# A change to a kernel

A Trainium2 kernel in Tile for eight cores. Each change is traced through the code before it is run; then its result is given, and at the end why.

## The inputs

From the reference program:

~~~python
D_MODEL = 1024
BATCH = 1
SEQ = 1024
DEPTH = 2
N_MIXERS = 2
N_CONV_LAYERS = (DEPTH + 1) // 2
N_GDN_LAYERS = DEPTH // 2
D_FF = 4 * D_MODEL
CONV_WIDTH = 31
GDN_HEADS = 8
GDN_HEAD_K = D_MODEL // GDN_HEADS
GDN_HEAD_V = D_MODEL // GDN_HEADS
GDN_KEY_DIM = GDN_HEADS * GDN_HEAD_K
GDN_VAL_DIM = GDN_HEADS * GDN_HEAD_V
GDN_QKV_DIM = 2 * GDN_KEY_DIM + GDN_VAL_DIM
GDN_IN_DIM = GDN_QKV_DIM + GDN_VAL_DIM + 2 * GDN_HEADS
SHORT_CONV_WIDTH = 4
CHUNK = 64
NORM_EPS = 1e-6
kernel_name = 'hybrid_conformer_conv_gated_deltanet_trunk'
~~~

The reference program's inputs, by name, type and shape, before any split over the cores:

~~~text
x: bfloat16 [1, 1024, 1024]
norm_mix_g: bfloat16 [2, 1024]
norm_ffn_g: bfloat16 [2, 1024]
final_norm_g: bfloat16 [1024]
cv_w_pw1: bfloat16 [1, 1024, 2048]
cv_b_pw1: bfloat16 [1, 2048]
cv_w_dw: bfloat16 [1, 31, 1024]
cv_b_dw: bfloat16 [1, 1024]
cv_ln_g: bfloat16 [1, 1024]
cv_ln_b: bfloat16 [1, 1024]
cv_w_pw2: bfloat16 [1, 1024, 1024]
cv_b_pw2: bfloat16 [1, 1024]
gdn_w_in: bfloat16 [1, 1024, 4112]
gdn_conv_w: bfloat16 [1, 4, 3072]
gdn_a_log: bfloat16 [1, 8]
gdn_dt_bias: bfloat16 [1, 8]
gdn_norm_g: bfloat16 [1, 128]
gdn_w_out: bfloat16 [1, 1024, 1024]
mlp_w1: bfloat16 [2, 1024, 4096]
mlp_w2: bfloat16 [2, 4096, 1024]
~~~

## The kernel

This version passes the check below.

~~~python
from concourse import mybir
import concourse.bass as bass
bf = mybir.dt.bfloat16
f32 = mybir.dt.float32
ACT = mybir.ActivationFunctionType
OP = mybir.AluOpType
G8 = [list(range(8))]
AC = ("core_a", "core_b", "hbm")
EPS = 1e-6
def input_shard_spec():
    return {
        "cv_w_dw": (None, None, AC),
        "cv_b_dw": (None, AC),
        "mlp_w1": (None, None, AC),
        "mlp_w2": (None, AC, None),
    }
def kernel(tc, ins, outs):
    nc = tc.nc
    out = outs[0]
    V, S, T, P = nc.vector, nc.scalar, nc.tensor, nc.gpsimd
    with tc.sbuf_pool(name="sb", bufs=1) as sb, tc.sbuf_pool(name="wk", bufs=2) as wk, \
            tc.psum_pool(name="ps", bufs=8) as pp, tc.manual_schedule(engines={mybir.EngineType.PE}):
        def bank(dt=f32, n=512):
            return pp.tile([128, n], dt, tag="b", name="bank")
        pid = nc.sync.partition_id()
        xt = sb.tile([128, 1024], bf, name="xt")
        for h in range(2):
            nc.sync.dma_start(out=xt[64 * h:64 * h + 64, :], in_=ins["x"][0][bass.ds(pid * 64 + h * 512, 64), :])
        wp1 = wk.tile([128, 8, 2, 128], bf, name="wp1", tag="zt")
        for j in range(2):
            nc.sync.dma_start(out=wp1[:, :, j, :], in_=ins["cv_w_pw1"][0][:, bass.ds(pid * 128 + j * 1024, 128)].rearrange("(k p) n -> p k n", p=128))
        NV = 103
        vr = sb.tile([NV, 128], bf, name="vr")
        def rows(q, r, n, ap):
            q.dma_start(out=vr[r:r + n, :], in_=ap)
        rows(S, 0, 16, ins["norm_mix_g"].rearrange("l (k p) -> (l k) p", p=128))
        rows(S, 71, 31, ins["cv_w_dw"][0])
        rows(S, 56, 1, ins["cv_b_dw"][:, :])
        for j in range(2):
            rows(nc.sync, 57 + j, 1, ins["cv_b_pw1"][:, bass.ds(pid * 128 + 1024 * j, 128)])
        rows(S, 16, 16, ins["norm_ffn_g"].rearrange("l (k p) -> (l k) p", p=128))
        rows(S, 32, 8, ins["cv_ln_g"][0].rearrange("(k p) -> k p", p=128))
        rows(S, 40, 8, ins["cv_ln_b"][0].rearrange("(k p) -> k p", p=128))
        rows(S, 48, 8, ins["cv_b_pw2"][0].rearrange("(k p) -> k p", p=128))
        for j in range(3):
            rows(nc.sync, 59 + 4 * j, 4, ins["gdn_conv_w"][0][:, bass.ds(pid * 128 + j * 1024, 128)])
        rows(S, 102, 1, ins["gdn_norm_g"][:, :])
        hp = sb.tile([128, 2], bf, name="hp")
        nc.sync.dma_start(out=hp[:, 0:1], in_=ins["gdn_dt_bias"][0][bass.ds(pid, 1)].partition_broadcast(128))
        nc.sync.dma_start(out=hp[:, 1:2], in_=ins["gdn_a_log"][0][bass.ds(pid, 1)].partition_broadcast(128))
        fg = sb.tile([128, 1024], bf, name="fg")
        nc.sync.dma_start(out=fg[:], in_=ins["final_norm_g"][:].partition_broadcast(128))
        idb = sb.tile([128, 128], bf, name="idb")
        idf = sb.tile([128, 128], f32, name="idf")
        for t in (idb, idf):
            P.memset(t[:], 0.0)
            P.affine_select(out=t[:], in_=t[:], pattern=[[-1, 128]], compare_op=OP.not_equal, fill=1.0, base=0, channel_multiplier=1)
        on1k = sb.tile([128, 128], bf, name="on1k")
        P.memset(on1k[:], 1.0 / 1024)
        on128 = sb.tile([128, 128], bf, name="on128")
        P.memset(on128[:], 1.0 / 128)
        ones = sb.tile([128, 128], bf, name="ones")
        P.memset(ones[:], 1.0)
        epst = sb.tile([128, 1], f32, name="epst")
        P.memset(epst[:], EPS)
        vc = sb.tile([128, NV], f32, name="vc")
        def bc(ap, shape):
            return ap.to_broadcast(shape)
        def fold(w, r, eng=V, after=None):
            for k in range(8):
                i = eng.tensor_scalar(out=w[:, k], in0=w[:, k], scalar1=vc[:, r + k:r + k + 1], scalar2=None, op0=OP.mult)
                if after is not None:
                    sched_after(i, after)
        last = [None]
        def SA(**kw):
            last[0] = S.activation(**kw)
            return last[0]
        def norm(hT, h, onesm, name):
            sq = wk.tile([128, 512], bf, name="nsq")
            SA(out=sq[:], in_=hT[:, h], func=ACT.Square)
            ps = bank()
            for k in range(8):
                T.matmul(ps[:, 0:64], lhsT=onesm[:], rhs=sq[:, k * 64:(k + 1) * 64], start=k == 0, stop=k == 7)
            sd = wk.tile([128, 64], f32, name="nsd")
            SA(out=sd[:], in_=ps[:, 0:64], func=ACT.Ln, bias=epst[:])
            rs = wk.tile([128, 64], f32, name="nrs")
            SA(out=rs[:], in_=sd[:], func=ACT.Exp, scale=-0.5)
            hn = wk.tile([128, 512], bf, name="nhn")
            V.tensor_tensor(out=hn[:].rearrange("p (k t) -> p k t", k=8), in0=hT[:, h].rearrange("p (k t) -> p k t", k=8),
                            in1=bc(rs[:].unsqueeze(1), [128, 8, 64]), op=OP.mult)
            return hn
        def allgather(src, h):
            dst = wk.tile([128, 8, 8, 64], bf, name=f"ag{h}", bufs=1)
            d = dst[:].rearrange("p r k t -> p r (k t)")
            with tc.collective(replica_groups=G8, shared_outs=[d], sems=1) as cc:
                inc = cc.remote_dma_broadcast_einops(d, src[:], remote_sem=cc.sems[0], repeat="R p f -> S p R f")
                cc.wait_inc(cc.sems[0], inc, acquire=[d])
            return dst
        def alltoall(src, dst):
            with tc.collective(replica_groups=G8, shared_outs=[dst], sems=1) as cc:
                inc = cc.remote_dma_broadcast_einops(dst, src, remote_sem=cc.sems[0], rearrange="R p S f -> S p R f")
                cc.wait_inc(cc.sems[0], inc, acquire=[dst])
        def new_h():
            return sb.tile([128, 2, 512], f32, name="hT", tag="hT", bufs=2)
        def sched_after(i, j):
            tc.add_manual_dep(i.ins, j.ins.name if hasattr(j, "ins") else j.name, mybir.DependencyInfo(mybir.DependencyClass.NoSync, mybir.DependencyReason.DATA), reason="order")
        gate = []
        def gated(d):
            tc.add_manual_dep(d.ins, gate[0].ins.name, mybir.DependencyInfo(mybir.DependencyClass.Sync, mybir.DependencyReason.DATA), reason="load after")
        def drain(*gens):
            for g in gens:
                for _ in g:
                    pass
        def weave(main, *fillers):
            fs = list(fillers)
            for n in main:
                for _ in range(n or 0):
                    while fs:
                        try:
                            next(fs[0])
                            break
                        except StopIteration:
                            fs.pop(0)
            return fs
        def preload(func=None):
            i = S.preload_act_table(func) if func else S.preload_act_table_set("natural_log_exp_and_others")
            if last[0] is not None:
                sched_after(i, last[0])
            last[0] = i
        preload()
        def warm(n):
            ps = bank()
            for _ in range(n):
                T.matmul(ps[:], lhsT=idb[:], rhs=xt[:, 0:512], start=True, stop=True)
        px = bank(bf, 1024)
        for k in range(8):
            T.transpose(px[:, k * 128:(k + 1) * 128], xt[:, k * 128:(k + 1) * 128], idb[:])
        h0 = new_h()
        for h, f in enumerate((V.tensor_copy, S.copy)):
            f(h0[:, h].rearrange("p (k t) -> p k t", k=8), px[:].rearrange("p (k h t) -> p h k t", k=8, h=2)[:, h])
        ub = sb.tile([128, 32 + 1024], bf, name="ub")
        V.memset(ub[:, 0:32], 0.0)
        ags = [allgather(norm(h0, h, on1k, "a"), h) for h in range(2)]
        pv = bank(bf, 1024)
        T.transpose(pv[:, 0:NV], vr[:], idb[0:NV, 0:NV])
        V.tensor_copy(vc[:], pv[:, 0:NV])
        fold(wp1, 0)
        dg = wk.tile([128, 31, 128], bf, name="dg", tag="rv", bufs=1)
        for k in range(31):
            V.tensor_scalar(out=dg[:, k, :], in0=idb[:], scalar1=vc[:, 71 + k:72 + k], scalar2=None, op0=OP.mult)
        preload(ACT.Sigmoid)
        warm(10)
        for h in range(2):
            ag = ags[h]
            pa, pg = bank(), bank()
            for j, ps in ((1, pg), (0, pa)):
                for k in range(8):
                    T.matmul(ps[:], lhsT=wp1[:, k, j, :], rhs=ag[:, :, k, :], start=k == 0, stop=k == 7)
            sg = wk.tile([128, 512], bf, name="sg", tag="rl")
            sgi = SA(out=sg[:], in_=pg[:], func=ACT.Sigmoid, bias=vc[:, 58:59])
            if h == 0:
                gate[:] = [sgi]
            V.scalar_tensor_tensor(out=ub[:, 32 + 512 * h:544 + 512 * h], in0=pa[:], scalar=vc[:, 57:58], in1=sg[:], op0=OP.add, op1=OP.mult)
        preload()
        wp2 = sb.tile([128, 8, 1024], bf, name="wp2", tag="wsq")
        gated(nc.sync.dma_start(out=wp2[:], in_=ins["cv_w_pw2"][0].rearrange("(k p) n -> p k n", p=128)))
        w1 = [sb.tile([128, 8, 512], bf, name="w1_0", tag="w1"), None]
        w2 = [sb.tile([128, 4, 1024], bf, name="w2_0", tag="w2"), None]
        def load_w1(l):
            gated(nc.sync.dma_start(out=w1[l][:], in_=ins["mlp_w1"][l].rearrange("(k p) n -> p k n", p=128)))
        def load_w2(l):
            gated(nc.sync.dma_start(out=w2[l][:], in_=ins["mlp_w2"][l].rearrange("(k p) n -> p k n", p=128)))
        h0b = new_h()
        V.tensor_tensor(out=h0b[:].rearrange("p h (k t) -> p h k t", k=8), in0=h0[:].rearrange("p h (k t) -> p h k t", k=8),
                        in1=bc(vc[:, 48:56].unsqueeze(1).unsqueeze(3), [128, 2, 8, 64]), op=OP.add)
        crs = [None, None]
        def conv(h):
            ps = bank()
            for k in range(31):
                T.matmul(ps[:], lhsT=dg[:, k, :], rhs=ub[:, 2 + k + 512 * h:514 + k + 512 * h], start=k == 0, stop=k == 30)
                if k % 4 == 3:
                    yield
            cs = wk.tile([128, 8, 64], bf, name="cs")
            SA(out=cs[:], in_=ps[:].rearrange("p (s t) -> p s t", s=8), func=ACT.Identity, bias=vc[:, 56:57])
            crs[h] = wk.tile([128, 8, 64], bf, name="cr")
            alltoall(cs[:], crs[h][:])
        tri = sb.tile([128, 128], f32, name="tri")
        onesf = sb.tile([128, 128], f32, name="onesf")
        mneg = sb.tile([128, 2, 128], bf, name="mneg")
        bd = sb.tile([128, 8, 128], bf, name="bd")
        nm = sb.tile([128, 7, 128], bf, name="nm")
        nm1T = sb.tile([128, 128], bf, name="nm1T")
        gd = sb.tile([128, 12, 128], bf, name="gd")
        Yall = sb.tile([128, 6, 4, 128], bf, name="Yall")
        dtb = sb.tile([128, 1], f32, name="dtb")
        lgb = sb.tile([128, 2, 8, 64], bf, name="lgb")
        nea = sb.tile([128, 1], f32, name="nea")
        def consts():
            gated(P.tensor_copy(lgb[:], bc(vc[:, 32:48].rearrange("p (w k) -> p w k", w=2).unsqueeze(3), [128, 2, 8, 64])))
            gated(P.memset(tri[:], 1.0))
            P.affine_select(out=tri[:], in_=tri[:], pattern=[[1, 128]], compare_op=OP.is_ge, fill=0.0, base=0, channel_multiplier=-1)
            gated(P.memset(onesf[:], 1.0))
            gated(P.memset(mneg[:], 0.0))
            for w in range(2):
                P.affine_select(out=mneg[:, w, :], in_=mneg[:, w, :], pattern=[[1, 128]], compare_op=OP.is_ge, fill=-1e30, base=w - 1, channel_multiplier=-1)
            gated(P.memset(bd[:], 1.0))
            for l in range(7):
                b = 1 << l
                v = bd[:, l, :].rearrange("p (c b) -> p c b", b=b)
                P.affine_select(out=v, in_=v, pattern=[[-b, 128 // b], [0, b]], compare_op=OP.is_ge, fill=0.0, base=0, channel_multiplier=1)
                P.affine_select(out=v, in_=v, pattern=[[b, 128 // b], [0, b]], compare_op=OP.is_ge, fill=0.0, base=b - 1, channel_multiplier=-1)
            V.tensor_tensor(out=nm[:], in0=bd[:, 0:7, :], in1=bd[:, 1:8, :], op=OP.subtract)
            P.affine_select(out=nm[:], in_=nm[:], pattern=[[0, 7], [-1, 128]], compare_op=OP.is_ge, fill=0.0, base=0, channel_multiplier=1)
            V.tensor_tensor(out=nm1T[:], in0=bd[:, 0, :], in1=bd[:, 1, :], op=OP.subtract)
            P.affine_select(out=nm1T[:], in_=nm1T[:], pattern=[[1, 128]], compare_op=OP.is_ge, fill=0.0, base=0, channel_multiplier=-1)
            for k in range(12):
                V.tensor_scalar(out=gd[:, k, :], in0=idb[:], scalar1=vc[:, 59 + k:60 + k], scalar2=None, op0=OP.mult)
            V.memset(Yall[:], 0.0)
            gated(V.tensor_copy(dtb[:], hp[:, 0:1]))
            gated(SA(out=nea[:], in_=hp[:, 1:2], func=ACT.Exp))
            V.tensor_scalar(out=nea[:], in0=nea[:], scalar1=-1.0, scalar2=None, op0=OP.mult)
        consts()
        drain(conv(0))
        sls = [None, None]
        wg = sb.tile([128, 8, 4, 128], bf, name="wg")
        wab = sb.tile([128, 8, 16], bf, name="wab")
        def ln_silu(h):
            cr = crs[h]
            pm = bank()
            for s in range(8):
                T.matmul(pm[:, 0:64], lhsT=on1k[:], rhs=cr[:, s, :], start=s == 0, stop=s == 7)
            xc = wk.tile([128, 8, 64], bf, name="xc")
            gate[:] = [V.tensor_tensor(out=xc[:], in0=cr[:], in1=bc(pm[:, 0:64].unsqueeze(1), [128, 8, 64]), op=OP.subtract)]
            sq = wk.tile([128, 8, 64], bf, name="lsq", tag="nsq")
            SA(out=sq[:], in_=xc[:], func=ACT.Square)
            yield 2
            pv2 = bank()
            for s in range(8):
                T.matmul(pv2[:, 0:64], lhsT=on1k[:], rhs=sq[:, s, :], start=s == 0, stop=s == 7)
            sd = wk.tile([128, 64], f32, name="lsd")
            SA(out=sd[:], in_=pv2[:, 0:64], func=ACT.Ln, bias=epst[:])
            rs = wk.tile([128, 64], f32, name="lrs")
            SA(out=rs[:], in_=sd[:], func=ACT.Exp, scale=-0.5)
            V.tensor_tensor(out=xc[:], in0=xc[:], in1=bc(rs[:].unsqueeze(1), [128, 8, 64]), op=OP.mult)
            preload(ACT.Silu)
            V.tensor_tensor(out=xc[:], in0=xc[:], in1=lgb[:, 0], op=OP.mult)
            V.tensor_tensor(out=xc[:], in0=xc[:], in1=lgb[:, 1], op=OP.add)
            sls[h] = wk.tile([128, 8, 64], bf, name="sl")
            SA(out=sls[h][:], in_=xc[:], func=ACT.Silu)
            preload()
            yield 9
        h1 = new_h()
        mags = [None, None]
        def square_mm(w, src, hin, hout, h):
            po = bank()
            for m in range(8):
                for s in range(8):
                    T.matmul(po[:, m * 64:(m + 1) * 64], lhsT=w[:, s, m * 128:(m + 1) * 128], rhs=src[:, s, :], start=s == 0, stop=s == 7)
                if m % 2:
                    yield
            V.tensor_tensor(out=hout[:, h], in0=po[:], in1=hin[:, h], op=OP.add)
            mags[h] = allgather(norm(hout, h, on1k, "m"), h)
            yield 3
        zts, sds, rvs = {}, {}, {}
        def up(l, h, ag):
            zts[h] = wk.tile([128, 4, 512], bf, name="zt")
            for m in range(4):
                ps = bank()
                for k in range(8):
                    T.matmul(ps[:], lhsT=w1[l][:, k, m * 128:(m + 1) * 128], rhs=ag[:, :, k, :], start=k == 0, stop=k == 7)
                    if k == 3:
                        yield
                r = wk.tile([128, 512], bf, name="rl")
                gate[:] = [SA(out=r[:], in_=ps[:], func=ACT.Relu)]
                V.tensor_tensor(out=zts[h][:, m, :], in0=r[:], in1=r[:], op=OP.mult)
                yield
        def down(l, h):
            sds[h] = wk.tile([128, 8, 8, 64], bf, name="sd", bufs=1)
            for m in range(8):
                ps = bank()
                for k in range(4):
                    T.matmul(ps[:], lhsT=w2[l][:, k, m * 128:(m + 1) * 128], rhs=zts[h][:, k, :], start=k == 0, stop=k == 3)
                (V.tensor_copy if m % 2 else S.copy)(sds[h][:, :, m, :], ps[:].rearrange("p (s t) -> p s t", s=8))
                yield
            rvs[h] = wk.tile([128, 8, 512], bf, name="rv", bufs=1)
            alltoall(sds[h][:].rearrange("p s m t -> p s (m t)"), rvs[h][:])
        def fold_in(hin, hout, h, after):
            ps = bank()
            for r in range(8):
                T.matmul(ps[:], lhsT=idb[:], rhs=rvs[h][:, r, :], start=r == 0, stop=r == 7)
            V.tensor_tensor(out=hout[:, h], in0=ps[:], in1=hin[:, h], op=OP.add)
            after(hout, h)
        def steps(g, n):
            for _ in range(n):
                next(g)
        cB = conv(1)
        for _ in range(4):
            next(cB)
        rest = weave(ln_silu(0), cB)
        load_w1(0)
        drain(*rest)
        drain(square_mm(wp2, sls[0], h0b, h1, 0))
        fold(w1[0], 16)
        drain(ln_silu(1))
        load_w2(0)
        uA = up(0, 0, mags[0])
        steps(uA, 3)
        drain(square_mm(wp2, sls[1], h0b, h1, 1))
        drain(uA)
        gags = [None, None]
        def after_mlp0(h2, h):
            gags[h] = allgather(norm(h2, h, on1k, "g"), h)
        for j in range(4):
            gated(nc.sync.dma_start(out=wg[:, :, j, :], in_=ins["gdn_w_in"][0][:, bass.ds(pid * 128 + j * 1024, 128)].rearrange("(k p) n -> p k n", p=128)))
        gated(nc.sync.dma_start(out=wab[:], in_=ins["gdn_w_in"][0][:, 4096:4112].rearrange("(k p) n -> p k n", p=128)))
        drain(down(0, 0))
        h2 = new_h()
        uB = up(0, 1, mags[1])
        steps(uB, 6)
        fold_in(h1, h2, 0, after_mlp0)
        drain(uB)
        fold(wg, 8)
        wa = sb.tile([128, 8, 2], bf, name="wa")
        vpid = V.partition_id()
        for w in range(2):
            V.tensor_tensor(out=wa[:, :, w:w + 1], in0=wab[:, :, bass.ds(vpid + 8 * w, 1)], in1=vc[:, 8:16].unsqueeze(2), op=OP.mult)
        drain(down(0, 1))
        pb = sb.tile([128, 3, 4 + 1024], bf, name="pb", tag="t6")
        V.memset(pb[:, :, 0:4], 0.0)
        wo = sb.tile([128, 8, 1024], bf, name="wo", tag="wsq")
        St = sb.tile([128, 8, 128], bf, name="St")
        def b1(ap, n=4):
            return bc(ap.unsqueeze(1), [128, n, 128])
        class Gdn:
            def __init__(s, c):
                s.c = c
                s.kq = None
            def tile(s, shape, dt, name, **kw):
                return wk.tile(shape, dt, name=name, **kw)
            def proj(s, js):
                ag = gags[s.c]
                for j in js:
                    ps = bank()
                    for k in range(8):
                        T.matmul(ps[:], lhsT=wg[:, k, j, :], rhs=ag[:, :, k, :], start=k == 0, stop=k == 7)
                        if k == 3:
                            yield
                    if j < 3:
                        V.tensor_copy(pb[:, j, 4 + 512 * s.c:516 + 512 * s.c], ps[:])
                    else:
                        s.zs = s.tile([128, 512], bf, "zs")
                        s.last = SA(out=s.zs[:], in_=ps[:], func=ACT.Silu)
                    yield
            def gates(s):
                ag = gags[s.c]
                pa = bank()
                for i in range(4):
                    for k in range(8):
                        for j in range(2):
                            T.matmul(pa[64 * j:64 * j + 64, 2 * i:2 * i + 2], lhsT=ag[:, 2 * i + j, k, :], rhs=wa[:, k, :], start=k == 0, stop=k == 7)
                    if i % 2:
                        yield
                pav = pa[:, 0:8].rearrange("p (i w) -> p w i", w=2)
                ga = s.tile([128, 2, 4], f32, "ga")
                V.tensor_scalar(out=ga[:, 0, :], in0=pav[:, 0, :], scalar1=dtb[:], scalar2=None, op0=OP.add)
                V.tensor_scalar(out=ga[:, 1, :], in0=pav[:, 1, :], scalar1=-1.0, scalar2=None, op0=OP.mult)
                gn = s.tile([128, 2, 4], f32, "gn")
                V.scalar_tensor_tensor(out=gn[:], in0=ga[:], scalar=-1.0, in1=ga[:], op0=OP.mult, op1=OP.min)
                SA(out=gn[:], in_=gn[:], func=ACT.Exp)
                SA(out=gn[:], in_=gn[:], func=ACT.Ln, bias=1.0)
                V.scalar_tensor_tensor(out=gn[:], in0=ga[:], scalar=0.0, in1=gn[:], op0=OP.max, op1=OP.add)
                gg = s.tile([128, 4], f32, "gg")
                V.tensor_scalar(out=gg[:], in0=gn[:, 0, :], scalar1=nea[:], scalar2=None, op0=OP.mult)
                s.lb = s.tile([128, 4], f32, "lb")
                V.tensor_scalar(out=s.lb[:], in0=gn[:, 1, :], scalar1=-1.0, scalar2=None, op0=OP.mult)
                yield
                pG = bank()
                T.matmul(pG[:, 0:4], lhsT=tri[:], rhs=gg[:], start=True, stop=True)
                T.matmul(pG[:, 4:8], lhsT=onesf[:], rhs=gg[:], start=True, stop=True, skip_group_check=True)
                s.G = s.tile([128, 2, 4], f32, "G")
                V.tensor_copy(s.G[:], pG[:, 0:8].rearrange("p (w i) -> p w i", w=2))
                yield
            def conv(s, js):
                c = s.c
                if s.kq is None:
                    s.kq = s.tile([128, 4, 2, 128], bf, "kq")
                    s.vt = s.tile([128, 4, 128], bf, "vt")
                for j in js:
                    dst = (s.kq[:, :, 1, :], s.kq[:, :, 0, :], s.vt[:])[j]
                    ps = bank()
                    for k in range(4):
                        T.matmul(ps[:], lhsT=gd[:, 4 * j + k, :], rhs=pb[:, j, 1 + k + 512 * c:1 + k + 512 * c + 512], start=k == 0, stop=k == 3)
                    s.last = SA(out=dst, in_=ps[:].rearrange("p (n t) -> p n t", n=4), func=ACT.Silu)
                    yield
            def prep(s):
                kq = s.kq
                s.sk = s.tile([128, 4, 2, 128], bf, "sk", bufs=1)
                V.tensor_tensor(out=s.sk[:], in0=kq[:], in1=kq[:], op=OP.mult)
                s.pkk = bank()
                for n in range(4):
                    T.matmul(s.pkk[:, 128 * n:128 * n + 128], lhsT=kq[:, n, 0, :], rhs=kq[:, n, 0, :], start=True, stop=True)
                yield 1
                pc = bank()
                for n in range(4):
                    for w in range(2):
                        T.matmul(pc[:, 2 * n + w:2 * n + w + 1], lhsT=s.sk[:, n, w, :], rhs=ones[:, 0:1], start=True, stop=True)
                lr = s.tile([128, 4, 2], f32, "lr")
                SA(out=lr[:], in_=pc[:, 0:8].rearrange("p (n w) -> p n w", w=2), func=ACT.Ln, bias=epst[:])
                Gc, Gl, lb = s.G[:, 0, :], s.G[:, 1, :], s.lb[:]
                s.ck = ck = s.tile([128, 4], f32, "ck")
                V.scalar_tensor_tensor(out=ck[:], in0=lr[:, :, 0], scalar=-0.5, in1=Gc, op0=OP.mult, op1=OP.subtract)
                rk = s.tile([128, 4, 4], f32, "rk")
                s.rq = rq = s.tile([128, 4], f32, "rq")
                tmp = s.tile([128, 4], f32, "tmp")
                V.tensor_tensor(out=tmp[:], in0=Gc, in1=lb, op=OP.add)
                V.scalar_tensor_tensor(out=rk[:, 0, :], in0=lr[:, :, 0], scalar=-0.5, in1=tmp[:], op0=OP.mult, op1=OP.add)
                V.scalar_tensor_tensor(out=rq[:], in0=lr[:, :, 1], scalar=-0.5, in1=Gc, op0=OP.mult, op1=OP.add)
                V.tensor_scalar(out=rq[:], in0=rq[:], scalar1=-2.4260151319598084, scalar2=None, op0=OP.add)
                P.tensor_copy(rk[:, 1, :], lb)
                P.tensor_tensor(out=rk[:, 2, :], in0=Gl, in1=ck[:], op=OP.add)
                P.tensor_copy(rk[:, 3, :], Gl)
                yield 2
                pk = bank()
                for n in range(4):
                    T.matmul(pk[:, 128 * n:128 * n + 128], lhsT=bc(rk[:, 0, n:n + 1], [128, 128]), rhs=idf[:], start=n == 0, stop=False, skip_group_check=True)
                T.matmul(pk[:], lhsT=idb[:], rhs=b1(mneg[:, 0, :]), start=False, stop=True, skip_group_check=True)
                Ek = s.tile([128, 4, 128], f32, "Ek", bufs=1)
                for n in range(4):
                    SA(out=Ek[:, n, :], in_=pk[:, 128 * n:128 * n + 128], func=ACT.Exp, bias=ck[:, n:n + 1])
                s.MT = s.tile([128, 4, 128], bf, "MT")
                V.tensor_tensor(out=s.MT[:], in0=s.pkk[:].rearrange("p (n t) -> p n t", n=4), in1=Ek[:], op=OP.mult)
                s.X = s.tile([128, 4, 128], bf, "X")
                s.XT = s.tile([128, 4, 128], bf, "XT")
                V.tensor_tensor(out=s.XT[:], in0=s.MT[:], in1=b1(nm1T[:]), op=OP.mult)
                V.tensor_tensor(out=s.XT[:], in0=s.XT[:], in1=b1(idb[:]), op=OP.add)
                yield 3
                pt = bank(bf, 1024)
                for n in range(4):
                    T.transpose(pt[:, 128 * n:128 * n + 128], s.XT[:, n, :], idb[:])
                S.copy(s.X[:], pt[:, 0:512].rearrange("p (n t) -> p n t", n=4))
                s.ex = s.tile([128, 4, 4], f32, "ex")
                SA(out=s.ex[:], in_=rk[:], func=ACT.Exp)
                yield 1
            def prep2(s):
                kq, ex = s.kq, s.ex
                s.TQ = s.tile([128, 4, 2, 128], bf, "TQ")
                s.VK = s.tile([128, 4, 2, 128], bf, "VK")
                s.DQ = s.tile([128, 4, 2, 128], f32, "DQ", bufs=1)
                pt = bank(bf, 1024)
                for n in range(4):
                    T.transpose(pt[:, 128 * n:128 * n + 128], s.vt[:, n, :], idb[:])
                    T.transpose(pt[:, 512 + 128 * n:512 + 128 * n + 128], kq[:, n, 0, :], idb[:])
                def e4(i):
                    return bc(ex[:, i, :].unsqueeze(2), [128, 4, 128])
                pv_, pk_ = (pt[:, 512 * i:512 * i + 512].rearrange("p (n t) -> p n t", n=4) for i in range(2))
                V.tensor_tensor(out=s.VK[:, :, 0, :], in0=pv_, in1=e4(1), op=OP.mult)
                V.tensor_tensor(out=s.VK[:, :, 1, :], in0=pk_, in1=e4(0), op=OP.mult)
                V.tensor_tensor(out=s.TQ[:, :, 1, :], in0=pk_, in1=e4(2), op=OP.mult)
                yield
                pqk = bank()
                for n in range(4):
                    T.matmul(pqk[:, 128 * n:128 * n + 128], lhsT=kq[:, n, 0, :], rhs=kq[:, n, 1, :], start=True, stop=True)
                pq = bank()
                for n in range(4):
                    T.matmul(pq[:, 128 * n:128 * n + 128], lhsT=bc(s.rq[:, n:n + 1], [128, 128]), rhs=idf[:], start=n == 0, stop=False, skip_group_check=True)
                er = s.tile([128, 4, 128], f32, "er")
                SA(out=er[:], in_=pq[:].rearrange("p (n t) -> p n t", n=4), func=ACT.Exp)
                V.tensor_tensor(out=s.DQ[:, :, 0, :], in0=kq[:, :, 1, :], in1=er[:], op=OP.mult)
                yield
                T.matmul(pq[:], lhsT=idb[:], rhs=b1(mneg[:, 1, :]), start=False, stop=True, skip_group_check=True)
                Eq = s.tile([128, 4, 128], f32, "Eq", bufs=1)
                for n in range(4):
                    SA(out=Eq[:, n, :], in_=pq[:, 128 * n:128 * n + 128], func=ACT.Exp, bias=s.ck[:, n:n + 1])
                V.tensor_tensor(out=s.TQ[:, :, 0, :], in0=pqk[:].rearrange("p (n t) -> p n t", n=4), in1=Eq[:], op=OP.mult)
                P.tensor_tensor(out=s.DQ[:, :, 1, :], in0=b1(idf[:]), in1=e4(3), op=OP.mult)
                yield
            def inv(s):
                X, XT, MT = s.X, s.XT, s.MT
                for l in range(1, 7):
                    b = 1 << l
                    def half(ap, w):
                        return ap.rearrange("p n (q w b) -> p n q w b", w=2, b=b)[:, :, :, w, :]
                    def packed(ap):
                        return ap[:, 0:256].rearrange("p (n q b) -> p n q b", n=4, b=b)
                    Y = Yall[:, l - 1]
                    p1 = bank()
                    for i in range(4):
                        T.matmul(packed(p1)[:, i], lhsT=MT[:, i, :], rhs=half(X[:], 0)[:, i], start=True, stop=True)
                    V.tensor_tensor(out=half(Y, 0), in0=packed(p1), in1=bc(half(nm[:, l, :].unsqueeze(1), 0), [128, 4, 64 // b, b]), op=OP.mult)
                    yield 1
                    if l < 6:
                        p2 = bank()
                        for i in range(4):
                            T.matmul(packed(p2)[:, i], lhsT=XT[:, i, :], rhs=half(Y, 0)[:, i], start=True, stop=False)
                            T.matmul(packed(p2)[:, i], lhsT=idb[:], rhs=half(X[:], 0)[:, i], start=False, stop=True)
                    p3 = bank()
                    for i in range(4):
                        T.matmul(packed(p3)[:, i], lhsT=Y[:, i, :], rhs=half(XT[:], 1)[:, i], start=True, stop=True)
                    V.tensor_tensor(out=half(XT[:], 1), in0=packed(p3), in1=half(XT[:], 1), op=OP.add)
                    if l < 6:
                        S.copy(half(X[:], 0), packed(p2))
                    yield 1
            def post(s):
                s.UW = s.tile([128, 4, 2, 128], bf, "UW")
                s.QP = s.tile([128, 4, 2, 128], bf, "QP")
                s.BB = s.tile([128, 4, 128], f32, "BB")
                UW, QP, BB = s.UW, s.QP, s.BB
                def w2v(ps):
                    return ps[:].rearrange("p (n w t) -> p n w t", n=2, w=2)
                for g in range(2):
                    ps = bank()
                    for i in range(2):
                        n = 2 * g + i
                        T.matmul(ps[:, 256 * i:256 * i + 256], lhsT=s.XT[:, n, :], rhs=s.VK[:, n, :, :], start=True, stop=True)
                    (S.copy if g else V.tensor_copy)(UW[:, 2 * g:2 * g + 2], w2v(ps))
                yield 1
                pbb = bank()
                for g in range(2):
                    ps = bank()
                    for i in range(2):
                        n = 2 * g + i
                        T.matmul(ps[:, 256 * i:256 * i + 256], lhsT=UW[:, n, 1, :], rhs=s.TQ[:, n, :, :], start=True, stop=True)
                    V.tensor_tensor(out=QP[:, 2 * g:2 * g + 2], in0=s.DQ[:, 2 * g:2 * g + 2], in1=w2v(ps), op=OP.subtract)
                    for i in range(2):
                        n = 2 * g + i
                        T.matmul(pbb[:, 128 * n:128 * n + 128], lhsT=s.TQ[:, n, 1, :], rhs=UW[:, n, 0, :], start=True, stop=True, skip_group_check=True)
                S.copy(BB[:], pbb[:].rearrange("p (n t) -> p n t", n=4))
                yield 1
            def scan(s):
                for i in range(4):
                    n = 4 * s.c + i
                    if n == 7:
                        break
                    if n == 0:
                        V.tensor_copy(St[:, 1, :], s.BB[:, 0, :])
                        continue
                    ps = bank()
                    T.matmul(ps[:, 0:128], lhsT=s.QP[:, i, 1, :], rhs=St[:, n, :], start=True, stop=True)
                    V.tensor_tensor(out=St[:, n + 1, :], in0=ps[:, 0:128], in1=s.BB[:, i, :], op=OP.add)
                    yield 1
            def out(s):
                po = bank()
                for i in range(4):
                    n = 4 * s.c + i
                    T.matmul(po[:, 128 * i:128 * i + 128], lhsT=s.UW[:, i, 0, :], rhs=s.TQ[:, i, 0, :], start=True, stop=n == 0, skip_group_check=True)
                    if n:
                        T.matmul(po[:, 128 * i:128 * i + 128], lhsT=St[:, n, :], rhs=s.QP[:, i, 0, :], start=False, stop=True, skip_group_check=True)
                sq = wk.tile([128, 512], bf, name="osq", tag="nsq")
                SA(out=sq[:], in_=po[:], func=ACT.Square)
                yield 1
                ps = bank()
                T.matmul(ps[:], lhsT=on128[:], rhs=sq[:], start=True, stop=True)
                sd = s.tile([128, 512], f32, "osd")
                SA(out=sd[:], in_=ps[:], func=ACT.Ln, bias=epst[:])
                SA(out=sd[:], in_=sd[:], func=ACT.Exp, scale=-0.5)
                V.tensor_tensor(out=sd[:], in0=po[:], in1=sd[:], op=OP.mult)
                ys = s.tile([128, 8, 64], bf, "ys")
                s.lastv = V.scalar_tensor_tensor(out=ys[:].rearrange("p s t -> p (s t)"), in0=sd[:], scalar=vc[:, 102:103], in1=s.zs[:], op0=OP.mult, op1=OP.mult)
                s.yr = s.tile([128, 8, 64], bf, "yr")
                alltoall(ys[:], s.yr[:])
                yield 3
        A, B = Gdn(0), Gdn(1)
        def chain(*gens):
            for g in gens:
                yield from g
        def silus(g, js, z):
            preload(ACT.Silu)
            yield from g.conv(js)
            if z:
                yield from g.proj((3,))
            g.last = last[0]
            preload()
        drain(A.proj((1, 0)), A.gates())
        fold_in(h1, h2, 1, after_mlp0)
        drain(A.proj((2,)), silus(A, (1, 0, 2), True))
        gate[:] = [A.last]
        for m in range(2):
            gated(nc.sync.dma_start(out=wo[:, :, 512 * m:512 * m + 512], in_=ins["gdn_w_out"][0][:, 512 * m:512 * m + 512].rearrange("(k p) n -> p k n", p=128)))
        w1[1] = sb.tile([128, 8, 512], bf, name="w1_1", tag="w1")
        w2[1] = sb.tile([128, 4, 1024], bf, name="w2_1", tag="w2")
        load_w1(1)
        load_w2(1)
        f = weave(A.prep(), B.proj((1, 0, 2)), B.gates(), A.prep2(), silus(B, (1, 0, 2), True))
        f = weave(A.inv(), *f)
        h3 = new_h()
        f = weave(chain(A.post(), A.scan(), A.out()), *f, B.prep(), B.inv())
        fold(w1[1], 24, after=A.lastv)
        f = weave(chain(*f), square_mm(wo, A.yr, h2, h3, 0), B.prep2())
        drain(*f)
        uA, dA = up(1, 0, mags[0]), down(1, 0)
        f = weave(chain(B.post(), B.scan(), B.out()), uA, dA)
        if uA in f:
            f.remove(uA)
            drain(uA)
        steps(dA, 4)
        drain(square_mm(wo, B.yr, h2, h3, 1))
        drain(dA)
        ov = out[0].rearrange("(h r p) f -> h p r f", p=64, h=2)
        fin = sb.tile([64, 2, 1024], bf, name="fin")
        def after_mlp1(h4, h):
            hn = norm(h4, h, on1k, "f")
            pt = bank(bf, 1024)
            for k in range(8):
                T.transpose(pt[0:64, 128 * k:128 * k + 128], hn[:, k * 64:(k + 1) * 64], idb[:])
            V.tensor_tensor(out=fin[:, h], in0=pt[0:64, :], in1=fg[0:64, :], op=OP.mult)
            og = sb.tile([64, 8, 1024], bf, name="og", tag="wsq")
            with tc.collective(replica_groups=G8, shared_outs=[og[:]], sems=1) as cc:
                inc = cc.remote_dma_broadcast_einops(og[:], fin[:, h], remote_sem=cc.sems[0], repeat="R p f -> S p R f")
                cc.wait_inc(cc.sems[0], inc, acquire=[og[:]])
            nc.sync.dma_start(out=ov[h], in_=og[:])
        h4 = new_h()
        uB = up(1, 1, mags[1])
        steps(uB, 6)
        fold_in(h3, h4, 0, after_mlp1)
        drain(uB, down(1, 1))
        fold_in(h3, h4, 1, after_mlp1)
~~~

## The check

Each version is built for the chip and then run in the instruction-level simulator with its race detector on. The run must end, and the outputs must be finite and agree with the reference within bounds. A version can fail by a data race, a semaphore race, a deadlock, NaN or inf, wrong values, a read of memory that it has not written, or a refusal by the build. The simulator fills memory that was never written with NaN and refuses most reads of bytes that still belong to an earlier tile. Tile gives a tile its slot at its first write; tiles of one tag take their slots in the order in which the code first writes them, while other ready work may be reordered; a deadlock over slots is found when the kernel is built.

## Change 1, to the kernel above

~~~diff
--- before.py
+++ after.py
@@ -274,16 +274,20 @@
                 gate[:] = [SA(out=r[:], in_=ps[:], func=ACT.Relu)]
                 V.tensor_tensor(out=zts[h][:, m, :], in0=r[:], in1=r[:], op=OP.mult)
                 yield
-        def down(l, h):
-            sds[h] = wk.tile([128, 8, 8, 64], bf, name="sd", bufs=1)
+        def down(l, h, split=1):
+            w = 8 // split
+            sds[h] = wk.tile([128, split, 8, w, 64], bf, name="sd", bufs=1)
+            rvs[h] = wk.tile([128, split, 8, 64 * w], bf, name="rv", bufs=1)
             for m in range(8):
                 ps = bank()
                 for k in range(4):
                     T.matmul(ps[:], lhsT=w2[l][:, k, m * 128:(m + 1) * 128], rhs=zts[h][:, k, :], start=k == 0, stop=k == 3)
-                (V.tensor_copy if m % 2 else S.copy)(sds[h][:, :, m, :], ps[:].rearrange("p (s t) -> p s t", s=8))
+                (V.tensor_copy if m % 2 else S.copy)(sds[h][:, m // w, :, m % w, :], ps[:].rearrange("p (s t) -> p s t", s=8))
+                if m % w == w - 1:
+                    g = m // w
+                    alltoall(sds[h][:, g].rearrange("p s m t -> p s (m t)"), rvs[h][:, g])
                 yield
-            rvs[h] = wk.tile([128, 8, 512], bf, name="rv", bufs=1)
-            alltoall(sds[h][:].rearrange("p s m t -> p s (m t)"), rvs[h][:])
+            rvs[h] = [rvs[h][:, g] for g in range(split)] if split > 1 else rvs[h][:, 0]
         def fold_in(hin, hout, h, after):
             ps = bank()
             for r in range(8):
@@ -419,6 +423,8 @@
                 P.tensor_copy(rk[:, 1, :], lb)
                 P.tensor_tensor(out=rk[:, 2, :], in0=Gl, in1=ck[:], op=OP.add)
                 P.tensor_copy(rk[:, 3, :], Gl)
+                s.ex = s.tile([128, 4, 4], f32, "ex")
+                SA(out=s.ex[:], in_=rk[:], func=ACT.Exp)
                 yield 2
                 pk = bank()
                 for n in range(4):
@@ -438,8 +444,6 @@
                 for n in range(4):
                     T.transpose(pt[:, 128 * n:128 * n + 128], s.XT[:, n, :], idb[:])
                 S.copy(s.X[:], pt[:, 0:512].rearrange("p (n t) -> p n t", n=4))
-                s.ex = s.tile([128, 4, 4], f32, "ex")
-                SA(out=s.ex[:], in_=rk[:], func=ACT.Exp)
                 yield 1
             def prep2(s):
                 kq, ex = s.kq, s.ex
@@ -570,9 +574,10 @@
                 yield from g.proj((3,))
             g.last = last[0]
             preload()
-        drain(A.proj((1, 0)), A.gates())
-        fold_in(h1, h2, 1, after_mlp0)
-        drain(A.proj((2,)), silus(A, (1, 0, 2), True))
+        def sumB():
+            fold_in(h1, h2, 1, after_mlp0)
+            yield
+        drain(A.proj((1, 0, 2)), silus(A, (1, 0, 2), True), A.gates())
         gate[:] = [A.last]
         for m in range(2):
             gated(nc.sync.dma_start(out=wo[:, :, 512 * m:512 * m + 512], in_=ins["gdn_w_out"][0][:, 512 * m:512 * m + 512].rearrange("(k p) n -> p k n", p=128)))
@@ -580,7 +585,7 @@
         w2[1] = sb.tile([128, 4, 1024], bf, name="w2_1", tag="w2")
         load_w1(1)
         load_w2(1)
-        f = weave(A.prep(), B.proj((1, 0, 2)), B.gates(), A.prep2(), silus(B, (1, 0, 2), True))
+        f = weave(A.prep(), sumB(), A.prep2(), B.proj((1, 0, 2)), B.gates(), silus(B, (1, 0, 2), True))
         f = weave(A.inv(), *f)
         h3 = new_h()
         f = weave(chain(A.post(), A.scan(), A.out()), *f, B.prep(), B.inv())
@@ -597,20 +602,35 @@
         drain(dA)
         ov = out[0].rearrange("(h r p) f -> h p r f", p=64, h=2)
         fin = sb.tile([64, 2, 1024], bf, name="fin")
-        def after_mlp1(h4, h):
-            hn = norm(h4, h, on1k, "f")
+        def finish(h, pieces):
+            hb = wk.tile([128, 512], bf, name="hb", tag="nhn")
+            sq = wk.tile([128, 512], bf, name="fsq", tag="nsq")
+            ps = bank()
+            n = 512 // len(pieces)
             pt = bank(bf, 1024)
+            for g, rv in enumerate(pieces):
+                c = slice(n * g, n * g + n)
+                for r in range(8):
+                    T.matmul(ps[:, c], lhsT=idb[:], rhs=rv[:, r, :], start=r == 0, stop=r == 7, skip_group_check=True)
+                V.tensor_tensor(out=hb[:, c], in0=ps[:, c], in1=h3[:, h, c], op=OP.add)
+                SA(out=sq[:, c], in_=hb[:, c], func=ACT.Square)
             for k in range(8):
-                T.transpose(pt[0:64, 128 * k:128 * k + 128], hn[:, k * 64:(k + 1) * 64], idb[:])
-            V.tensor_tensor(out=fin[:, h], in0=pt[0:64, :], in1=fg[0:64, :], op=OP.mult)
+                T.transpose(pt[0:64, 128 * k:128 * k + 128], hb[:, k * 64:(k + 1) * 64], idb[:])
+            pm = bank()
+            for k in range(8):
+                T.matmul(pm[0:64, 0:1], lhsT=sq[:, k * 64:(k + 1) * 64], rhs=on1k[:, 0:1], start=k == 0, stop=k == 7)
+            rs = wk.tile([64, 1], f32, name="frs")
+            SA(out=rs[:], in_=pm[0:64, 0:1], func=ACT.Ln, bias=epst[0:64])
+            SA(out=rs[:], in_=rs[:], func=ACT.Exp, scale=-0.5)
+            V.scalar_tensor_tensor(out=fin[:, h], in0=pt[0:64, :], scalar=rs[:], in1=fg[0:64, :], op0=OP.mult, op1=OP.mult)
             og = sb.tile([64, 8, 1024], bf, name="og", tag="wsq")
             with tc.collective(replica_groups=G8, shared_outs=[og[:]], sems=1) as cc:
                 inc = cc.remote_dma_broadcast_einops(og[:], fin[:, h], remote_sem=cc.sems[0], repeat="R p f -> S p R f")
                 cc.wait_inc(cc.sems[0], inc, acquire=[og[:]])
             nc.sync.dma_start(out=ov[h], in_=og[:])
-        h4 = new_h()
         uB = up(1, 1, mags[1])
         steps(uB, 6)
-        fold_in(h3, h4, 0, after_mlp1)
-        drain(uB, down(1, 1))
-        fold_in(h3, h4, 1, after_mlp1)
+        finish(0, [rvs[0]])
+        drain(uB, down(1, 1, 2))
+        warm(6)
+        finish(1, rvs[1])
~~~

### Trace

1. The hunks, in order.
- `down` gains `split`: `sds[h]` becomes [128, split, 8, w, 64] (tag `sd`) and `rvs[h]` [128, split, 8, 64*w] (tag `rv`). One `alltoall` is issued per group of w blocks, and `rvs[h]` ends as an AP or a list of APs.
- `s.ex` moves from the fourth segment of `prep` to its second.
- The fold of layer 0, half 1, moves into generator `sumB`; `A.gates()` follows the Silu work.
- The first GDN weave becomes prep, sumB, prep2, B.proj, B.gates, silus(B).
- `after_mlp1` and `h4` become `finish`, using tags `nhn`, `nsq`, a new `frs` and three banks. The last `down` uses split 2, followed by `warm(6)`.

2. `down` with split=1. w = 8, so m // 8 = 0 and m % 8 = m, and `sds[h][:, 0, :, m, :]` has shape [128, 8, 64], as before. At m = 7, `m % w == w - 1` is true, so one exchange of [128, 8, 512] goes out before the last yield. The final line turns `rvs[h]` into an AP only when the generator is exhausted. `drain` exhausts it for both layer 0 halves, and `drain(dA)` does so for layer 1 half 0. `fold_in` then indexes `rvs[h][:, r, :]` as [128, 512].

3. `down` with split=2. w = 4. m = 0 writes `[:, 0, :, 0, :]`. m = 3 writes `[:, 0, :, 3, :]` and sends g = 0. m = 4 writes `[:, 1, :, 0, :]` and m = 7 sends g = 1. Does the write at m = 4 hit bytes that the first exchange still reads? Group 0 covers elements 0..2047 of a partition and group 1 covers 2048..4095, so they are disjoint. Each source merges to [128, 8, 256] and the destination `rvs[h][:, g]` is also [128, 8, 256], matching "R p S f -> S p R f". `shared_outs=[dst]` now receives a slice of a tile; each call opens its own `tc.collective` with `sems=1`.

4. Slots of `rv` and `sd`, one buffer each. Bytes per partition are 8192 for either split, and `dg` in the same tag needs 7936. First writes run: dg, layer 0 half 0, layer 0 half 1, layer 1 half 0, layer 1 half 1. Does any first write precede the last reader of its predecessor in PE order? Layer 0 half 1 is read by `sumB`, which runs in the first weave, long before `dA`. Layer 1 half 0 is read by `finish(0, [rvs[0]])`, which stands before `down(1, 1, 2)`. No cycle arises there. Calling `tile()` earlier inside `down` takes no slot.

5. `A.gates` after `silus`. It reads `gags[0]`, `wa`, `dtb` and `nea`, all written earlier. `s.G` and `s.lb` are first read in the second segment of `prep`, after the drain. `g.last = last[0]` is captured before the closing `preload()`, so `gate[:] = [A.last]` names the zs Silu. Gates now follow the Ln/Exp preload.

6. The weave, by hand. `A.prep` yields 1, 2, 3, 1.
- First yield: `sumB` runs, setting `h2[:, 1]` and `gags[1]`.
- Yield 2: `sumB` stops and is popped; `A.prep2` takes two steps. It reads `s.ex`, `s.rq` and `s.ck`. Is `s.ex` there? `SA(out=s.ex[:], in_=rk[:], func=ACT.Exp)` now precedes `yield 2`, after all four rows of rk are written (one V line, three P lines). `s.vt` and `s.kq` come from A.conv.
- Yield 3: prep2's third step, then two steps of B.proj, whose `ag = gags[s.c]` runs after sumB.
- Last yield: a third B.proj step.

Left over are 3 proj, 4 gate and 5 silu steps, 12 in all; `A.inv` offers 6 × 2 = 12. The tail of `silus(B)` (its preload) runs as the next weave starts, before `B.prep`. So B.kq, B.G and B.lb exist by then.

7. Banks in that weave. With PE in program order, could eight be held by tiles whose release needs later PE work? `pkk` lives from segment 1 to the MT product in segment 3, and `pqk` and `pq` from prep2's second step to its third. `pk` lies in segment 3. The fold, norm, `pc` and `pt` banks are freed by V or ACT without later PE work. At most four depend on later PE instructions.

8. `hT` with two slots: h0, h0b, h1, h2, h3. h3 needs h1's slot, whose last reader is the add in `sumB`; h3's first write is in `square_mm(wo, ...)`, later. `ag1`: `gags[1]` replaces `mags[1]`, already consumed by `drain(uB)`; the next writer follows B's projections. Dropping h4 removes one user.

9. `finish`, sums. For half 1, n = 256: piece 0 fills columns 0..255 and piece 1 columns 256..511. Column 256g is block m = 4g, so `h3[:, h, c]` lines up. Does the second `start` destroy the first sum? The Trainium skill's PSUM page says first_mm clears written-bits over the bank, not data, and group 0 is complete by then, so its values stand. V reads columns 0..255 of the bank that PE writes next; Tile serializes two engines on one bank, so the collision is closed. `hb` and `sq` are written over both halves before the transposes and the `pm` matmuls read all of them.

10. `finish`, normalization. `pm[0:64, 0:1]` sums eight products of sq [128, 64] transposed by a column of 1/1024, giving the mean square of each token over 1024 channels. Ln with `epst[0:64]`, then Exp of -0.5 times it, gives the reciprocal root, one value per partition. `pt[0:64, :]` holds tokens on partitions and channels k*128+p on columns, so the per-partition scalar is right and `fg` multiplies channels. Rounding before rather than after scaling costs about the same in bf16.

11. `finish`, legality. The last V instruction has one PSUM tensor, `pt`; `fg` and `rs` are in SBUF starting at partition 0. Transposes keep bf16 in and out. The 64-partition Ln reads fp32 PSUM. `hb` and `fsq` match the 1024-byte slots of `nhn` and `nsq`; `frs` adds a few bytes.

12. `warm(6)` reads `idb` and `xt`, whose tags are not reused, into a fresh bank that nobody reads, as `warm(10)` did. `og` takes `wsq` after wo's last matmul, and the second after the first store.

13. Weighing. No step left a fault open. The riskiest new access is the pair of exchanges into halves of one `rv` tile; `rvs[h][:, g]` keeps them disjoint, and `finish(1, rvs[1])` reads each half after its own `wait_inc(..., acquire=[dst])`. The remaining doubt is how the collective treats a partial tile. The forecast is that the version passes.

Verdict before the run: it passes the check (chance of passing: 86 in 100).

### Result

The version passed the check.

## Why change 1 passed

A near version read memory that it had not written, or went out of bounds:

~~~text
concourse.bass_interp.WorkerFailure: Worker process crashed during simulation: 1 (exit code 1), 2 (exit code 1), 3 (exit code 1), 4 (exit code 1), 5 (exit code 1), 6 (exit code 1), 7 (exit code 1), 8 (exit code 1)
Worker 1 raised RuntimeError: Attempt to read data for sbuf tensor ex_1179 (id: 120) accessed memory that's uninitialized
(The other workers' errors are in this exception's `raised`, and on stderr.)
~~~

From that version to this one:

~~~diff
--- before.py
+++ after.py
@@ -425,4 +425,5 @@
                 P.tensor_copy(rk[:, 3, :], Gl)
                 s.ex = s.tile([128, 4, 4], f32, "ex")
+                SA(out=s.ex[:], in_=rk[:], func=ACT.Exp)
                 yield 2
                 pk = bank()
@@ -435,5 +436,4 @@
                 s.MT = s.tile([128, 4, 128], bf, "MT")
                 V.tensor_tensor(out=s.MT[:], in0=s.pkk[:].rearrange("p (n t) -> p n t", n=4), in1=Ek[:], op=OP.mult)
-                SA(out=s.ex[:], in_=rk[:], func=ACT.Exp)
                 s.X = s.tile([128, 4, 128], bf, "X")
                 s.XT = s.tile([128, 4, 128], bf, "XT")
~~~

The likeliest break was `prep2` reading `s.ex` too early; the code's order of yields decides it. `weave` runs as many filler steps as the main generator yields. At `prep`'s first yield (1) `sumB` runs. At `yield 2` `sumB` is exhausted and popped, and two `prep2` steps run; the first holds `V.tensor_tensor(out=s.VK[:, :, 0, :], in0=pv_, in1=e4(1), op=OP.mult)`, which reads `ex`. `SA(out=s.ex[:], in_=rk[:], func=ACT.Exp)` now stands before that yield, after the four lines that fill `rk`, so the read depends on a written tile.

The near version had allocated `s.ex` before `yield 2` but issued the `SA` only after the `MT` product, in the third segment. The message names `ex_1179` as "uninitialized"; it does not name the reader, but the only reads of `ex` traced before that `SA` are the three multiplies by `e4` in the first step of `prep2`. Its rule: a read traced before the tile's first write gets no dependency on that write and finds memory that is unwritten or still belongs to an earlier tile.

In the kernel before the change, the exponential sat in the fourth segment, yet `B.proj((1, 0, 2))` and `B.gates()` supply ten steps against `prep`'s seven, so `prep2` came only in the `A.inv()` weave. The split exchange is also closed: elements 0..2047 and 2048..4095 are disjoint, and each `wait_inc` makes later reads of its own `dst` wait.

The trace in hindsight. Step 6 decided it: it put two `prep2` steps at `yield 2` and asked whether `s.ex` was written by then, closing with the moved line. Recounted: `prep` yields 1 + 2 + 3 + 1 = 7, and the remaining 3 + 4 + 5 = 12 steps match `inv`'s 6 × 2. Step 13 named the two exchanges as the riskiest access, while the near run broke at `ex`. The doubt about the collective taking `rvs[h][:, g]` is settled for the simulator; a chip run is not run. Step 10's remark on rounding cost was an estimate, and the check's bounds held.

To carry over. When a filler generator is moved earlier in a yield-driven weave, count the yields and check that each tile it reads is written before the yield at which its first reading step runs; allocating the tile there is not enough.
